# A change to a kernel

A Trainium2 kernel in Tile. Each change is traced through the code before it is run; then its result is given, and at the end why.

## The inputs

From the reference program:

~~~python
D_MODEL = 1024
BATCH = 1
SEQ = 1024
DEPTH = 2
CONV_WIDTH = D_MODEL // 2
CONV_KSIZE = 31
RWKV_WIDTH = D_MODEL // 2
RWKV_HEAD = 64
RWKV_HEADS = RWKV_WIDTH // RWKV_HEAD
W_LORA = 64
A_LORA = 32
RWKV_IN = 3 * RWKV_WIDTH + 2 * (W_LORA + A_LORA)
EVEN_COLS = 3 * CONV_WIDTH + RWKV_IN + RWKV_WIDTH
GLA_HEADS = 4
GLA_DK = D_MODEL // 2
GLA_DV = D_MODEL
GLA_HK = GLA_DK // GLA_HEADS
GLA_HV = GLA_DV // GLA_HEADS
GLA_RANK = 16
GLA_TAU = 16.0
GLA_CHUNK = 64
ODD_COLS = 2 * GLA_DK + 2 * GLA_DV + 2 * GLA_RANK
DEEPNORM_ALPHA = (2 * DEPTH) ** 0.25
DEEPNORM_BETA = (8 * DEPTH) ** -0.25
LN_EPS = 1e-5
RWKV_GN_EPS = 64e-5
RMS_EPS = 1e-6
kernel_name = "hybrid_conv_rwkv7_gla_deepnorm_encoder"
_first_inputs = setup_inputs
_narrow_inputs = setup_inputs
~~~

The reference program's inputs, by name, type and shape:

~~~text
x: float32 [1, 1024, 1024]
l0_w_in: float32 [1024, 3776]
l0_conv_w: float32 [31, 512]
l0_conv_b: float32 [512]
l0_conv_ln_g: float32 [512]
l0_conv_ln_b: float32 [512]
l0_mu_shift: float32 [1728]
l0_w0: float32 [2, 512]
l0_w_up: float32 [2, 64, 512]
l0_a0: float32 [2, 512]
l0_a_up: float32 [2, 32, 512]
l0_k_k: float32 [512]
l0_k_a: float32 [512]
l0_r_k: float32 [8, 64]
l0_gn_g: float32 [512]
l0_gn_b: float32 [512]
l0_w_out: float32 [1024, 1024]
l0_ln_g: float32 [1024]
l0_ln_b: float32 [1024]
l1_w_in: float32 [1024, 3104]
l1_g_up: float32 [2, 16, 512]
l1_g_bias: float32 [2, 512]
l1_norm_g: float32 [1024]
l1_w_out: float32 [1024, 1024]
l1_ln_g: float32 [1024]
l1_ln_b: float32 [1024]
~~~

## The kernel

This version passes the check below. Parts that the changes do not touch are left out, as marked.

~~~python
import math
import numpy as np
import concourse.bass as bass
import concourse.tile as tile
from concourse import mybir
F32 = mybir.dt.float32
F32R = mybir.dt.float32r
U32 = mybir.dt.uint32
AF = mybir.ActivationFunctionType
ALU = mybir.AluOpType
PSUM = bass.MemoryType.PSUM
DRAM = bass.MemoryType.DRAM
P = 128
T = 1024
D = 1024
KT = D // P
CW = 512
NT = CW // P
KS = 31
HALO = KS // 2
ROWS = [slice(0, 64), slice(64, 128)]
LN_EPS = 1e-5
GN_EPS = 64e-5
RMS_EPS = 1e-6
ALPHA = 4.0 ** 0.25
CD = 0.5 * math.exp(-0.5)
L = 64
SLOTS = 7
SLOTS_X = 4
NCH = T // L
ZR = 96
V_MU = 0
V_MUL = 12
V_CB = 14
V_CG = 18
V_CLB = 22
V_KK = 26
V_KA = 30
V_RK = 34
V_GG = 38
V_GB = 42
V_NG = 46
V_CWT = 54
V_N = V_CWT + 4 * KS
C_ID = 0
C_MS = 128
C_IND = 256
C_SC = 384
C_KM = 896
C_YM = 960
C_N = 1088
D_SG = 0
D_ML = 512
D_MU = 640
D_N = 768
GH = 4
HV = 256
RANK = 16
R2 = 2 * RANK
GR = 3 * R2 + 2
def prog(tc, I, out, dbg=None):
    nc = tc.nc
    V, SP = nc.vector, nc.sync
    E = {"dbg": dbg}
    cp = tc.alloc_tile_pool(name="const", bufs=1, reuse_waits="tile")
    dp = tc.alloc_tile_pool(name="scratch", bufs=1, space=DRAM)
    cst = cp.tile([P, C_N], F32, name="cst")
    vec = cp.tile([P, V_N], F32, name="vec")
    eps = cp.tile([P, 4], F32, name="eps")
# ... lines 70 to 73 left out
    E["dts"] = cp.tile([P, 2, NT, NCH], F32, name="dts")
    E["ab"] = dp.tile([NCH, P, 2, NT, L, 2], F32, name="abd")
    E["kr"] = dp.tile([NCH, P, 2, NT, 2, L], F32, name="krd")
    E["vt"] = dp.tile([2, T, CW], F32, name="vtd")
    E["bv"] = dp.tile([P, NT, T], F32, name="bvd")
    E["ga"] = dp.tile([P, NT, T], F32, name="gad")
    E["gb"] = dp.tile([P, NT, T], F32, name="gbd")
    E["y"] = dp.tile([NCH, P, 2, NT, L], F32, name="yd")
    E["cv"] = dp.tile([P, NT, T], F32, name="cvd")
    E["xa"] = dp.tile([T, D], F32, name="xad")
    E["x1"] = dp.tile([T, D], F32, name="x1d")
    E["v1"] = dp.tile([P, KT, HV], F32, name="v1d")
    xp = tc.alloc_tile_pool(name="x", bufs=1, side="right", reuse_waits="tile")
    fp = tc.alloc_tile_pool(name="fps", bufs=2, space=PSUM, side="right", reuse_waits="tile")
    fp2 = tc.alloc_tile_pool(name="fps2", bufs=2, space=PSUM, side="right", reuse_waits="tile")
    cvp = tc.alloc_tile_pool(name="conv", bufs=1, side="right", reuse_waits="tile")
    gate = phase_a(tc, I, E, xp, [fp, fp2], cvp)
    if dbg is not None and "stopA" in dbg:
        for n in ("kr", "bk", "vt", "bv", "dts"):
            if n in dbg:
                SP.dma_start(dbg[n], E[n])
    delta = Delta(tc, E, I["zero"], fp)
    bz = tc.alloc_tile_pool(name="bz", bufs=2, reuse_waits="tile")
    delta.solve(bz, 0)
    gate(FIRST)
    pw = tc.alloc_tile_pool(name="m0a", bufs=1, reuse_waits="tile")
    half = lambda h: Out(tc, E, I["wo0"][:, 0:NT, h * 512:h * 512 + 512], pw, "owa", 2)
    first = half(0)
    conv_norm(tc, E, lambda n: cvp.tile([P, NT, 2 * P], F32, name="c", tag=("up", "cv")[n % 2]))
# ... lines 103 to 112 left out
    with tc.high_priority():
        for n in range(EAGER):
            conv.tile(0, n, nc.vector)
    rest = list(range(EAGER, 2 * KT))
    def fill(m):
        for n in rest[:m]:
            conv.tile(n // KT, n % KT)
        del rest[:m]
    def between(s):
        if s in INV:
            delta.invert(INV[s], bz)
        fill(PER[s] if s < len(PER) else 0)
# ... lines 125 to 141 left out
    cp.release()
def mm3(nc, ps, lhs, rhs, first, last):
    (lh, ll), (rh, rl) = lhs, rhs
    nc.tensor.matmul(ps, lhsT=lh, rhs=rh, start=first, stop=False)
    nc.tensor.matmul(ps, lhsT=lh, rhs=rl, start=False, stop=False)
    nc.tensor.matmul(ps, lhsT=ll, rhs=rh, start=False, stop=last)
HEADS = [(4 + t, t, 8 + t) for t in range(NT)]
CONV = [(12 + t, 16 + t) for t in range(NT)]
GATES = [(20 + j,) for j in range(2 * NT)]
EARLY = [CONV[0], HEADS[0], CONV[1], HEADS[1], CONV[2], HEADS[2], CONV[3], HEADS[3]]
LATE = GATES
FIRST = 3
EAGER = 4
JFP = 8
INV = {0: 2, 2: 3}
PER = (0,2,2,2,2,2,2,1)
SHARE = 704
def phase_a(tc, I, E, xp, pools, cvp):
    nc = tc.nc
    PE, V, A, G, SP = nc.tensor, nc.vector, nc.scalar, nc.gpsimd, nc.sync
    ST = nc.sync
    cst, vec, ident = E["cst"], E["vec"], E["ident"]
    xh = xp.tile([P, KT, T], F32R, name="xh")
    xl = xp.tile([P, KT, T], F32R, name="xl")
    def load_w(src, m):
        res = []
        s3 = src.rearrange("p (k m) -> p k m", m=m)
        for k in range(0, KT, 4):
            w = xp.tile([P, 4, P], F32, name="w", tag="w", bufs=2)
            wh = xp.tile([P, 4, P], F32R, name="wh", tag="wh", bufs=4)
            wl = xp.tile([P, 4, P], F32R, name="wl", tag="wl", bufs=4)
            SP.dma_start(w[:, :, :m], s3[:, k:k + 4])
            split(nc, wh[:, :, :m], wl[:, :, :m], w[:, :, :m], nc.gpsimd if k else nc.vector)
            res.append((wh, wl))
        return res, m
    todo = [(I["w0l"][d], ZR) for d in range(2)]
    for j in EARLY + LATE:
        todo += [(I["w0"][i], P) for i in j]
    ahead = []
    def fetch():
        if todo:
            ahead.append(load_w(*todo.pop(0)))
    def project():
        ws, m = ahead.pop(0)
        pools.append(pools.pop(0))
        res = [pools[0].tile([P, 512], F32, name="ps", tag="ps") for h in range(2)]
        for k4, (wh, wl) in enumerate(ws):
            for h in range(2):
                for k in range(4):
                    xx = [x_[:, 4 * k4 + k, hs[h]] for x_ in (xh, xl)]
                    mm3(nc, res[h][:m], (wh[:, k, :m], wl[:, k, :m]), xx, 4 * k4 + k == 0, 4 * k4 + k == KT - 1)
        fetch()
        return res
    hs = [slice(0, 512), slice(512, 1024)]
    def conv(t):
        pss = project()
        up = cvp.tile([P, T + 2 * HALO], F32, name="up", tag="up")
        V.memset(up[:, 0:HALO], 0.0)
        V.memset(up[:, HALO + T:], 0.0)
        for h in range(2):
            A.activation(up[:, HALO + h * 512:HALO + h * 512 + 512], pss[h], AF.Tanh, scale=0.5)
        pss = project()
        for h in range(2):
            u = up[:, HALO + h * 512:HALO + h * 512 + 512]
            V.scalar_tensor_tensor(u, u, 1.0, pss[h], ALU.add, ALU.mult)
        return t, up
    def taps(t, up):
        w = lambda i: vec[:, V_CWT + t * KS + i:V_CWT + t * KS + i + 1]
        cv = cvp.tile([P, T], F32, name="cv", tag="cv")
        V.tensor_scalar(cv, up[:, 0:T], w(0), vec[:, V_CB + t:V_CB + t + 1], ALU.mult, ALU.add)
        for i in range(1, KS):
            V.scalar_tensor_tensor(cv, up[:, i:i + T], w(i), cv, ALU.mult, ALU.add)
        ST.dma_start(E["cv"][:, t], cv)
    with (
        tc.tile_pool(name="a1", bufs=1, reuse_waits="tile") as p1,
        tc.tile_pool(name="a2", bufs=2, reuse_waits="tile") as p2,
        tc.tile_pool(name="atr", bufs=4, space=PSUM, reuse_waits="tile") as pt,
    ):
        fetch()
        for k in range(KT):
            xs = p1.tile([P, T], F32, name="xs", tag=("zk", "zr", "zv", "kk")[k % 4], bufs=2)
# ... lines 223 to 229 left out
        uwh = p1.tile([P, 2, CW], F32R, name="uwh")
        uwl = p1.tile([P, CW], F32R, name="uwl")
        uah = p1.tile([P, CW], F32R, name="uah")
        ual = p1.tile([P, CW], F32R, name="ual")
        us = p1.tile([P, 2, CW], F32, name="us", tag="zk", bufs=2)
# ... lines 235 to 238 left out
        us = p1.tile([P, CW], F32, name="us", tag="zr", bufs=2)
        SP.dma_start(us, I["aup"])
        split(nc, uah, ual, us)
        omu = p1.tile([P, 14], F32, name="omu")
        hmu = p1.tile([P, 14], F32, name="hmu")
        ka2 = p1.tile([P, 4], F32, name="ka2")
        oka2 = p1.tile([P, 4], F32, name="oka2")
        rk2 = p1.tile([P, NT], F32, name="rk2")
        one = p1.tile([P, P], F32R, name="one")
# ... lines 248 to 252 left out
        wa = p1.tile([P, 2, 2, NT], F32, name="wa")
# ... lines 254 to 257 left out
        def by_head(src, name):
            hi = p2.tile([P, 512], F32R, name="hh", tag="ta")
            lo = p2.tile([P, 512], F32R, name="hl", tag="b")
            split(nc, hi, lo, src, G)
            ps = pt.tile([P, 512], F32, name=name, tag="pt")
            PE.matmul(ps, lhsT=one, rhs=hi, start=True, stop=False)
            PE.matmul(ps, lhsT=one, rhs=lo, start=False, stop=True)
            return ps
        def shifted(pss, m, col, dst):
            z = p2.tile([P, T + 2], F32, name="z", tag="z")
            V.memset(z[:m, 0:1], 0.0)
            V.memset(z[:m, T + 1:T + 2], 0.0)
            for h in range(2):
                A.copy(z[:m, 1 + h * 512:513 + h * 512], pss[h][:m])
            A.activation(dst, z[:m, 1:T + 1], AF.Copy, scale=omu[:m, col:col + 1])
            sm = p2.tile([P, T], F32, name="sm", tag="sm", bufs=1)
            G.tensor_tensor(sm[:m], z[:m, 0:T], z[:m, 2:T + 2], ALU.add)
            V.scalar_tensor_tensor(dst, sm[:m], hmu[:m, col:col + 1], dst, ALU.mult, ALU.add)
        low = [p1.tile([P, T], F32R, name=f"low{d}") for d in range(2)]
        loa = p1.tile([P, T], F32R, name="loa")
        for d in range(2):
            pss = project()
            lo = p2.tile([ZR, T], F32, name="lo", tag="kms", bufs=2)
            shifted(pss, ZR, V_MUL + d, lo)
            A.activation(lo[0:64], lo[0:64], AF.Tanh)
            hi = low[d][0:64] if d == 0 else p2.tile([64, T], F32R, name="hi", tag="sm", bufs=1)
# ... lines 284 to 287 left out
            ah = p2.tile([ZR, T], F32R, name="ah", tag="kms", bufs=2)
# ... lines 289 to 291 left out
        def heads(t):
            zs = []
            for j, nm in ((4, "k"), (0, "r"), (8, "v")):
                pss = project()
                z = p1.tile([P, T], F32, name="z" + nm, tag="z" + nm, bufs=2)
                shifted(pss, P, V_MU + j + t, z)
                zs.append(z)
                if nm == "k":
                    kk = p1.tile([P, T], F32, name="kk", tag="kk", bufs=2)
# ... lines 301 to 307 left out
                if nm == "v":
                    zr = p2.tile([P, T], F32, name="zr", tag="kms", bufs=2)
                    G.tensor_copy(zr, z[:, ::-1])
                    for d, zd in enumerate((z, zr)):
                        dst = E["vt"][d].rearrange("(n p) (e q c) -> p n e q c", p=P, e=2, c=64)
                        for h in range(2):
                            ps = pt.tile([P, 4, P], F32, name="pvt", tag="pt")
                            for n in range(4):
                                PE.transpose(ps[:, n, :], zd[:, (4 * h + n) * P:(4 * h + n + 1) * P], ident)
                            vt = p2.tile([P, 4, 2, 64], F32, name="vt", tag="vt")
# ... lines 318 to 321 left out
            kms = p2.tile([P, T], F32, name="kms", tag="kms", bufs=2)
            c3 = lambda ap: ap.rearrange("p (n i) -> p n i", i=L)
            for d in range(2):
                rev = (lambda ap: ap) if d == 0 else (lambda ap: ap[:, ::-1])
                for h in range(2):
                    tk = hs[h] if d == 0 else hs[1 - h]
                    nn = slice(8 * h, 8 * h + 8)
                    b = p2.tile([P, 512], F32, name="b", tag="b")
                    ta = p2.tile([P, 512], F32, name="ta", tag="ta")
# ... lines 331 to 335 left out
                    ):
                        ps = pt.tile([P, 512], F32, name="plo", tag="pt")
# ... lines 338 to 342 left out
                    e = p2.tile([P, 8, L + 1], F32, name="e", tag="e")
# ... lines 344 to 347 left out
                    km = p2.tile([P, 512], F32, name="km", tag="km") if d else kms[:, tk]
                    A.activation(km, ta, AF.Identity, scale=ka2[:, t:t + 1], bias=oka2[:, t:t + 1])
                    G.tensor_tensor(km, km, rev(k[:, tk]), ALU.mult)
                    ab = p2.tile([P, 8, L, 2], F32, name="ab", tag="ab", bufs=1)
                    kr = p2.tile([P, 8, 2, L], F32, name="kr", tag="kr", bufs=1)
# ... lines 353 to 362 left out
        def bonus(t, kms, r, v):
            G.tensor_tensor(kms, kms, r, ALU.mult)
            A.activation(kms, kms, AF.Copy, scale=rk2[:, t:t + 1])
            for h in range(2):
                ps = by_head(kms[:, hs[h]], "pbo")
                V.tensor_tensor(v[:, hs[h]], v[:, hs[h]], ps, ALU.mult)
            A.activation(v, v, AF.Identity, bias=vec[:, V_GB + t:V_GB + t + 1])
            ST.dma_start(E["bv"][:, t], v)
        def gate(j):
            dst = E["gb" if j >= NT else "ga"]
            pss = project()
            for h in range(2):
                g = cvp.tile([P, 512], F32, name="g", tag="g", bufs=2)
                A.activation(g, pss[h], AF.Silu if j >= NT else AF.Copy)
                ST.dma_start(dst[:, j % NT, hs[h]], g)
# ... lines 378 to 392 left out
class Delta:
    def __init__(self, tc, E, zero, fp):
        self.tc, self.E, self.zero, self.fp = tc, E, zero, fp
        pool = lambda **kw: tc.alloc_tile_pool(reuse_waits="tile", **kw)
        self.pi = pool(name="bi", bufs=1)
        self.pm = pool(name="bmm", bufs=2, space=PSUM)
        self.pools = [self.pm]
        self.batch, self.halves, self.spv, self.my = [], {}, {}, {}
    def close(self):
        for p in self.pools[::-1]:
            p.release()
    def solve(self, bz, b, now=True):
        self.batch.append(self.pi.tile([P, 4, 2, NT, L], F32, name=f"xa{b}"))
        for s in range(4 * b, 4 * b + 4):
            self.system(s, bz)
        if now:
            self.invert(b, bz)
    def system(self, s, bz):
        nc, E = self.tc.nc, self.E
        ab = bz.tile([P, 2, NT, L, 2], F32, name="ab1", tag="ab1", bufs=3)
        nc.sync.dma_start(ab, E["ab"][s])
        strict = E["cst"][:, C_MS:C_MS + 64].unsqueeze(1).broadcast_to([P, 2 * NT, L])
        ps = self.pm.tile([P, 2 * NT, L], F32, name="psa", tag="mm")
        for d in range(2):
            for t in range(NT):
                for e, rw in enumerate(ROWS):
                    nc.tensor.matmul(ps[ROWS[1 - e], d * NT + t], lhsT=ab[rw, d, t, :, 0], rhs=ab[rw, d, t, :, 1], start=True, stop=True)
        nc.vector.tensor_tensor(self.batch[s // 4][:, s % 4].rearrange("p d t i -> p (d t) i"), ps, strict, ALU.mult)
    def invert(self, bi, bz):
        nc = self.tc.nc
        V = nc.vector
        eng = nc.gpsimd if bi % 2 else V
        xa = self.batch[bi]
        z = bz.tile([P, 32, 32], F32, name="zi", tag="zi")
        xn = bz.tile([P, 32, 32], F32, name="xn", tag="xn")
# ... lines 428 to 433 left out
        for j in range(1, 31):
            tmp = bz.tile([P, 31 - j, j], F32, name="tmp", tag=f"tmp{bi % 2}")
# ... lines 436 to 445 left out
    def join(self, s):
        nc, pm = self.tc.nc, self.pm
        PE, A = nc.tensor, nc.scalar
        U = 2 * NT
# ... lines 450 to 452 left out
        ps = pool.tile([P, 2, U, 32], F32, name="pj", tag=tag)
# ... lines 454 to 464 left out
    def load(self, s):
        nc, E = self.tc.nc, self.E
        SP = nc.sync
        ab, kr, ls, rs = self.stacks[s % 2]
        f = lambda ap: ap.rearrange("p d t i -> p (d t) i")
        for e, rw in enumerate(ROWS):
            SP.dma_start(ab[rw, :, :, P - P * e:2 * P - P * e].rearrange("p d t c -> p (d t) c"),
                         E["ab"][s, rw].rearrange("p d t i w -> p (d t) (i w)"))
        for w in range(2):
            SP.dma_start(f(kr[:, :, :, 2 * w]), f(E["kr"][s, :, :, :, w]))
        copy = nc.scalar.copy if s < 2 else nc.gpsimd.tensor_copy
        for e, rw in enumerate(ROWS):
            copy(f(ls[rw, :, :, e, 64 - 64 * e:128 - 64 * e]), f(kr[rw, :, :, 0]))
            copy(f(rs[rw, :, :, e, 64:]), f(kr[rw, :, :, 2]))
    def operands(self, s):
        nc, E, pm = self.tc.nc, self.E, self.pm
        PE, V, A = nc.tensor, nc.vector, nc.scalar
# ... lines 482 to 484 left out
        kc = self.p2.tile([P, 2, NT, P], F32, name="kc", tag="kc", bufs=1)
        my = self.p2.tile([P, 2, NT, 2, P], F32, name="my", tag="my")
        self.my[s] = my
        causal = lambda r: cst[r, C_MS + 64:C_MS + 128].unsqueeze(1).broadcast_to([64, NT, 64])
        for d in range(2):
            ps = pm.tile([P, NT, P], F32, name="psb", tag="mm")
# ... lines 491 to 496 left out
            ps = pm.tile([P, NT, P], F32, name="psk", tag="mm")
# ... lines 498 to 501 left out
        for d in range(2):
            ps = pm.tile([P, NT, P], F32, name="psg", tag="mm")
# ... lines 504 to 511 left out
        for d in range(2):
            for h in range(2):
                ts = slice(2 * h, 2 * h + 2)
                ps = self.py.tile([P, 2, 2, P], F32, name="psm", tag="my")
# ... lines 516 to 522 left out
    def values(self, s):
        sp = self.p2.tile([P, 2, NT, 2, L], F32, name="spv", tag="spv")
        src = self.E["vt"].rearrange("d n (e t c) -> d n e t c", e=2, c=L)
        for d in range(2):
            for e in range(2):
                self.tc.nc.sync.dma_start(sp[ROWS[1 - e], d, :, e, :], src[d, s * L:s * L + L, e])
        self.spv[s] = sp
    def chain(self, s):
        nc = self.tc.nc
        PE, V, A = nc.tensor, nc.vector, nc.scalar
        my, spv = self.my.pop(s), self.spv.pop(s)
        heads = [(t, e) for t in range(NT) for e in range(2)]
        if s + 1 < NCH:
            for d in range(2):
                pf = self.pf.tile([P, NT, L], F32, name="pf", tag="pf")
# ... lines 538 to 542 left out
        yst = self.p2.tile([P, 2, NT, L], F32, name="yst", tag="yst", bufs=1)
        py = self.pf.tile([P, 2, NT, L], F32, name="py", tag="py", bufs=1)
# ... lines 545 to 551 left out
    def run(self, between):
        tc, V, A = self.tc, self.tc.nc.vector, self.tc.nc.scalar
        self.p2 = tc.alloc_tile_pool(name="b2", bufs=2, reuse_waits="tile", side="right")
        self.py = tc.alloc_tile_pool(name="bpy", bufs=2, space=PSUM, reuse_waits="tile")
        self.pf = tc.alloc_tile_pool(name="bpf", bufs=1, space=PSUM, reuse_waits="tile")
# ... lines 557 to 560 left out
        for i in range(2):
            ls = self.p2.tile([P, 2, NT, 2, P], F32, name=f"ls{i}", bufs=1)
            rs = self.p2.tile([P, 2, NT, 2, P], F32, name=f"rs{i}", bufs=1)
            ab = self.p2.tile([P, 2, NT, 2 * P], F32, name=f"ab{i}", bufs=1)
            kr = self.p2.tile([P, 2, NT, 3, L], F32, name=f"kr{i}", bufs=1)
# ... lines 566 to 592 left out
LNEXP = "natural_log_exp_and_others"
def rsqrt(nc, y, v, eps, pool):
    V, A = nc.vector, nc.scalar
    n = y.shape[-1]
    ve = pool.tile([P, n], F32, name="nve", tag="nve")
    t = pool.tile([P, n], F32, name="nt", tag="nt")
    V.tensor_scalar(ve, v, eps, None, ALU.add)
    A.activation(y, ve, AF.Ln)
    A.activation(y, y, AF.Exp, scale=-0.5)
    V.tensor_tensor(t, y, y, ALU.mult)
    V.scalar_tensor_tensor(t, t, -0.5, ve, ALU.mult, ALU.mult)
    V.scalar_tensor_tensor(y, t, 1.5, y, ALU.add, ALU.mult)
def conv_norm(tc, E, tile_c):
    nc = tc.nc
    PE, V, A, G, SP = nc.tensor, nc.vector, nc.scalar, nc.gpsimd, nc.sync
    vec, ident = E["vec"], E["ident"]
    fl = lambda ap: ap.rearrange("p t i -> p (t i)")
    with tc.tile_pool(name="cn", bufs=2, reuse_waits="tile") as pk, tc.tile_pool(name="cnp", bufs=2, space=PSUM, reuse_waits="tile") as pp:
        mv = pk.tile([P, KT, 2], F32, name="mv", bufs=1)
        rs = pk.tile([P, KT, 2], F32, name="rs", bufs=1)
        ct = pk.tile([P, KT, NT, P], F32, name="ct", bufs=1)
        for n in range(KT):
# ... lines 615 to 617 left out
            ps = pp.tile([P, NT, P], F32, name="pct", tag="ps")
# ... lines 619 to 621 left out
            st = pk.tile([P, 6], F32, name="st", tag="st")
# ... lines 623 to 628 left out
        for n in range(KT):
            tk = slice(n * P, n * P + P)
            ga = pk.tile([P, NT, P], F32, name="ga", tag="ga")
# ... lines 632 to 634 left out
            ps = pp.tile([P, NT, P], F32, name="pcb", tag="ps")
# ... lines 636 to 644 left out
            SP.dma_start(E["ga"][:, :, tk], c[:, :, half])
def split(nc, hi, lo, src, eng=None):
    nc.scalar.copy(hi, src)
    (eng or nc.vector).tensor_tensor(lo, src, hi.bitcast(F32), ALU.subtract)
class Out:
    def __init__(self, tc, E, w, pw, tag, stages=2, room=None):
        nc = tc.nc
        _, self.n, self.cols = w.shape
        self.tc, self.E = tc, E
        hs = [slice(h, h + 512) for h in range(0, self.cols, 512)]
        wh = pw.tile([P, self.n, self.cols], F32R, name=tag + "h", tag=tag + "h")
        wl = pw.tile([P, self.n - (room is not None), self.cols], F32R, name=tag + "l", tag=tag + "l")
        self.w = [[(wh[:, k, h], wl[:, k, h]) for h in hs] for k in range(self.n - (room is not None))]
        if room:
            self.w.append([(wh[:, self.n - 1, h], room.tile([P, 512], F32R, name="lor1")) for h in hs])
        for k in range(self.n):
            for i, h in enumerate(hs):
                ws = room.tile([P, 512], F32, name="gup") if room else pw.tile([P, 512], F32, name="ws", tag=tag + "s", bufs=stages)
                nc.sync.dma_start(ws, w[:, k, h])
                split(nc, *self.w[k][i], ws)
    def norm(self, rows, pw):
        self.lnr = pw.tile([P, 2, D], F32, name="lnr", bufs=1)
        self.tc.nc.sync.dma_start(self.lnr, rows.unsqueeze(0).broadcast_to([P, 2, D]))
    def add(self, lh, ll, resid, alpha, pk, pp, tag):
        nc = self.tc.nc
        x = pk.tile([P, self.cols], F32, name="xr", tag="xr", bufs=3)
        nc.sync.dma_start(x, resid)
        for h in range(0, self.cols, 512):
            hs = slice(h, h + 512)
            ps = pp.tile([P, 512], F32, name="po", tag=tag)
            for k in range(self.n):
                mm3(nc, ps, (lh(k), ll(k)), self.w[k][h // 512], k == 0, k == self.n - 1)
            nc.vector.scalar_tensor_tensor(x[:, hs], x[:, hs], alpha, ps, ALU.mult, ALU.add)
        return x
    def layernorm(self, x, pk, share=0):
        nc, E = self.tc.nc, self.E
        V, A, G = nc.vector, nc.scalar, nc.gpsimd
        st = pk.tile([P, 2, 6], F32, name="ost", tag="ost")
        mv = pk.tile([P, 4], F32, name="omv", tag="omv")
# ... lines 684 to 696 left out
class ConvHalf:
    def __init__(self, tc, I, E, fp, half, first):
        self.tc, self.I, self.E, self.fp, self.half, self.proj = tc, I, E, fp, half, [first]
        self.pk = tc.alloc_tile_pool(name="m0b", bufs=2, reuse_waits="tile")
    def tile(self, h, n, eng=None):
        nc, E, pk = self.tc.nc, self.E, self.pk
        if len(self.proj) == h:
            self.proj.append(self.half(h))
        tk, hs = slice(n * P, n * P + P), slice(h * 512, h * 512 + 512)
        c = pk.tile([P, NT, P], F32, name="ya", tag="c")
        nc.sync.dma_start(c, E["ga"][:, :, tk])
        lh = pk.tile([P, NT, P], F32R, name="lh", tag="lh")
        ll = pk.tile([P, NT, P], F32R, name="ll", tag="ll")
        split(nc, lh, ll, c, eng or nc.gpsimd)
        x = self.proj[h].add(lambda k: lh[:, k], lambda k: ll[:, k], self.I["x"][tk, hs], ALPHA, pk, self.fp, "ps")
        nc.sync.dma_start(E["xa"][tk, hs], x)
def mix0(tc, I, E, fp, delta):
    nc = tc.nc
    PE, V, A, G, SP = nc.tensor, nc.vector, nc.scalar, nc.gpsimd, nc.sync
# ... lines 716 to 718 left out
    wbp = tc.alloc_tile_pool(name="m0w", bufs=1, reuse_waits="tile")
    proj = Out(tc, E, I["wo0"][:, NT:], wbp, "owb", 2)
    def block(i, stage):
        res = [delta.pi.tile([P, KT, HV], F32R, name=f"blk{i}{j}", tag=f"xa{2 * i + j}") for j in range(2)]
        for k in range(0, KT, 2):
            w = stage()
            load = SP.dma_start(w, I["w1"][i].rearrange("p (k m) -> p k m", m=HV)[:, k:k + 2])
            if i:
                tc.keep_in_program_order(load)
            split(nc, res[0][:, k:k + 2], res[1][:, k:k + 2], w)
        return res
    vh, vl = block(0, lambda: wbp.tile([P, 2, HV], F32, name="ws", tag="owbs", bufs=2))
    pk = tc.alloc_tile_pool(name="m0c", bufs=2, reuse_waits="tile")
    cen = pk.tile([P, P], F32R, name="cen", bufs=1)
    V.scalar_tensor_tensor(cen, ind, -1.0 / 64, ident, ALU.mult, ALU.add)
    one = pk.tile([P, P], F32R, name="one", bufs=1)
    V.tensor_copy(one, ind)
    delta.close()
    x1p = tc.alloc_tile_pool(name="x1", bufs=1, side="right", reuse_waits="tile")
    x1 = [x1p.tile([P, KT, T], F32R, name=f"x1{i}") for i in "hl"]
    pp = tc.alloc_tile_pool(name="m0t", bufs=6, space=PSUM, reuse_waits="tile")
    tc.keep_in_program_order(A.preload_act_table_set(LNEXP))
    def load(n):
        tk = slice(n * P, n * P + P)
        y = pk.tile([P, NT, P], F32, name="yf", tag="yf", bufs=3)
        yb = pk.tile([P, NT, P], F32, name="yb", tag="yb")
        gb = pk.tile([P, NT, P], F32, name="gb", tag="gb")
        bv = pk.tile([P, NT, P], F32, name="bv", tag="bv")
        for c in range(2):
            cs = slice(c * L, c * L + L)
            SP.dma_start(y[:, :, cs], E["y"][2 * n + c, :, 0])
            SP.dma_start(yb[:, :, cs], E["y"][NCH - 2 - 2 * n + c, :, 1])
        SP.dma_start(gb, E["gb"][:, :, tk])
        SP.dma_start(bv, E["bv"][:, :, tk])
        return y, yb, gb, bv
    def by_head(m, src, name):
        hi, lo = (wbp.tile([P, NT * P], F32R, name=nm, tag="owbs", bufs=2) for nm in ("hi", "lo"))
        split(nc, hi, lo, src)
        ps = fp.tile([P, 512], F32, name=name, tag="ps")
        PE.matmul(ps, lhsT=m, rhs=hi, start=True, stop=False)
        PE.matmul(ps, lhsT=m, rhs=lo, start=False, stop=True)
        return ps
    def rwkv(y, yb, gb, bv):
        lh = pk.tile([P, NT, P], F32R, name="lh", tag="lh", bufs=3)
        ll = pk.tile([P, NT, P], F32R, name="ll", tag="ll", bufs=3)
# ... lines 764 to 768 left out
        A.activation(fl(yb), pv, AF.Ln, scale=1.0 / 64, bias=E["eps_gn"])
        A.activation(yb, yb, AF.Exp, scale=-0.5)
# ... lines 771 to 776 left out
    def turn(n, x):
        tk = slice(n * P, n * P + P)
        for h in range(2):
            pt = pp.tile([P, NT, P], F32, name="px", tag="ps")
            for k in range(NT):
                PE.transpose(pt[:, k], x[:, (4 * h + k) * P:(4 * h + k + 1) * P], ident)
            split(nc, x1[0][:, 4 * h:4 * h + 4, tk], x1[1][:, 4 * h:4 * h + 4, tk], pt)
    lp = tc.alloc_tile_pool(name="l1c", bufs=2, reuse_waits="tile", side="right")
    gup = [lp.tile([GR, CW], F32R, name="gup") for d in range(2)]
    lor = [lp.tile([GR, 512], F32R, name="lor1") for h in range(2)]
    wv = tc.alloc_tile_pool(name="m0v", bufs=2, reuse_waits="tile", side="right")
    wr2 = wv.tile([P, KT, 2 * R2], F32R, name="wr2", bufs=1)
    def weights():
        wr = wv.tile([P, KT, R2], F32, name="wr", tag="w1")
        tc.keep_in_program_order(SP.dma_start(wr, I["w1l"].rearrange("p (k m) -> p k m", m=R2)))
        A.copy(wr2[:, :, 0:R2], wr)
        V.tensor_tensor(wr2[:, :, R2:], wr, wr2[:, :, 0:R2].bitcast(F32), ALU.subtract)
        for d in range(2):
            gs = wv.tile([GR, CW], F32, name="gs", tag="w1")
            SP.dma_start(gs, I["gup"][:, d])
            A.copy(gup[d], gs)
            V.tensor_tensor(gup[d][2 * R2:GR - 1], gs[2 * R2:GR - 1], gup[d][2 * R2:GR - 1].bitcast(F32), ALU.subtract)
            V.memset(lor[d][3 * R2:].bitcast(F32), 1.0)
    def low(n0, n1):
        tk = slice(n0 * P, n1 * P)
        m = tk.stop - tk.start
        ps = pp.tile([P, 512], F32, name="psl", tag="ps")
# ... lines 804 to 809 left out
        t = wv.tile([R2, 512], F32, name="lt", tag="w1")
# ... lines 811 to 819 left out
    def values(n):
        tk = slice(n * P, n * P + P)
        ps = pp.tile([P, HV], F32, name="psv", tag="ps")
        for k in range(KT):
            mm3(nc, ps, (x1[0][:, k, tk], x1[1][:, k, tk]), (vh[:, k], vl[:, k]), k == 0, k == KT - 1)
        v = wv.tile([P, HV], F32, name="v", tag="v")
        A.copy(v, ps)
        SP.dma_start(E["v1"][:, n], v)
    proj.norm(I["ln0"], wv)
    order = [3, 4, 2, 5, 1, 6, 0, 7]
    loaded = [load(n) for n in order[:2]]
    ahead = []
    def step(i):
        if i < KT:
            ahead.append(rwkv(*loaded.pop(0)))
        if i + 2 < KT:
            loaded.append(load(order[i + 2]))
# ... lines 837 to 839 left out
    for i, n in enumerate(order):
# ... lines 841 to 848 left out
        if i == 2:
            kq = block(1, lambda: wv.tile([P, 2, HV], F32, name="w1", tag="w1"))
# ... lines 851 to 867 left out
def layer1(tc, I, E, x1, x1p, start, out):
    nc = tc.nc
    PE, V, A, G, SP = nc.tensor, nc.vector, nc.scalar, nc.gpsimd, nc.sync
    vec, ident = E["vec"], E["ident"]
    x1h, x1l = x1
    hs = [slice(0, 512), slice(512, 1024)]
    lp, gup, lor, kq, first = start
    wp = tc.alloc_tile_pool(name="g1w", bufs=2, side="right", reuse_waits="tile")
    pp = tc.alloc_tile_pool(name="g1p", bufs=3, space=PSUM, reuse_waits="tile")
    o = None
    todo = [(I["w1"][i], HV) for i in range(2, 3 * GH)]
    ahead = [kq]
    def fetch():
        if not todo:
            return
        src, m = todo.pop(0)
        wh = wp.tile([P, KT, HV], F32R, name="w1h", tag="w1h")
        wl = wp.tile([P, KT, HV], F32R, name="w1l", tag="w1l")
        for k in range(0, KT, 2):
            w = wp.tile([P, 2, HV], F32, name="w1", tag="w1")
            SP.dma_start(w, src.rearrange("p (k m) -> p k m", m=m)[:, k:k + 2])
            split(nc, wh[:, k:k + 2], wl[:, k:k + 2], w)
        ahead.append((wh, wl))
    def project(w, j):
        wh, wl = w
        js = slice(j * P, j * P + P)
        for h in range(2):
            ps = pp.tile([P, 512], F32, name="ps1", tag="ps1")
            for k in range(KT):
                mm3(nc, ps, (wh[:, k, js], wl[:, k, js]), (x1h[:, k, hs[h]], x1l[:, k, hs[h]]), k == 0, k == KT - 1)
            yield h, ps
    pz = tc.alloc_tile_pool(name="g1z", bufs=1, space=PSUM, reuse_waits="tile")
    def gates(t):
        w = ahead.pop(0)
        for j in range(2):
            for h, ps in project(w, j):
                g = wp.tile([P, NT, P], F32, name="g1", tag="w1")
                A.activation(g.rearrange("p n i -> p (n i)"), ps, AF.Silu)
                pt = pz.tile([P, NT, P], F32, name="pot", tag="z")
                ob = o[:, t, 4 * h:4 * h + 4, j * P:j * P + P]
                for n in range(NT):
                    PE.transpose(pt[:, n], ob[:, n], ident)
                V.scalar_tensor_tensor(ob, pt, vec[:, V_NG + 2 * t + j:V_NG + 2 * t + j + 1], g, ALU.mult, ALU.mult)
        fetch()
    with (
        tc.tile_pool(name="g1b", bufs=2, side="right", reuse_waits="tile") as pb,
        tc.tile_pool(name="g1q", bufs=4, space=PSUM, reuse_waits="tile") as pq,
    ):
# ... lines 916 to 922 left out
        def decays(t):
            res = []
            for d in range(2):
                b = pb.tile([P, T], F32, name="b1", tag="b1", bufs=4)
                rev = (lambda ap: ap) if d == 0 else (lambda ap: ap[:, ::-1])
                for h in range(2):
                    ps = pz.tile([P, 512], F32, name="pz", tag="z")
                    PE.matmul(ps, lhsT=gup[d][:, t * P:t * P + P], rhs=lor[h], start=True, stop=True)
                    bh = b[:, hs[h]]
                    A.activation(bh, ps, AF.Abs)
                    A.activation(bh, bh, AF.Exp, scale=-1.0)
                    A.activation(bh, bh, AF.Ln, bias=1.0)
                    V.scalar_tensor_tensor(bh, ps, 0.0, bh, ALU.min, ALU.subtract)
                    V.tensor_tensor_scan(rev(bh), sg, rev(bh), 0.0, ALU.mult, ALU.add)
                mid, end = (63, 127) if d == 0 else (64, 0)
                bm = pb.tile([P, 2, KT], F32, name="bm", tag="bm", bufs=4)
                V.tensor_copy(bm[:, 0], n3(b)[:, :, mid])
                V.tensor_tensor(n3(b), n3(b), bm[:, 0].unsqueeze(2).broadcast_to([P, KT, P]), ALU.subtract)
                nxt = slice(1, KT) if d == 0 else slice(0, KT - 1)
                cur = slice(0, KT - 1) if d == 0 else slice(1, KT)
                V.tensor_tensor(bm[:, 1, cur], n3(b)[:, cur, end], bm[:, 0, nxt], ALU.add)
                A.activation(bm[:, 1, cur], bm[:, 1, cur], AF.Exp, scale=1.0 / 16)
                res.append((b, bm[:, 1]))
            return res
        def inputs(t):
            vt = pb.tile([P, KT, HV], F32, name="vt1", tag="vt1")
            if t == 0:
                SP.dma_start(vt, E["v1"])
            else:
                wh, wl = ahead.pop(0)
            for m in range(NT if t else 0):
                ps = pp.tile([P, 2, HV], F32, name="psv", tag="ps1")
                for i in range(2):
                    tk = slice((2 * m + i) * P, (2 * m + i + 1) * P)
                    for k in range(KT):
                        mm3(nc, ps[:, i], (x1h[:, k, tk], x1l[:, k, tk]), (wh[:, k], wl[:, k]), k == 0, k == KT - 1)
                A.copy(vt[:, 2 * m:2 * m + 2], ps)
            if t:
                fetch()
            w = ahead.pop(0)
            zk = pb.tile([P, T], F32, name="zk1", tag="zk1", bufs=1)
            zq = pb.tile([P, T], F32, name="zq1", tag="zq1", bufs=1)
            for h, ps in project(w, 0):
                A.copy(zk[:, hs[h]], ps)
            for h, ps in project(w, 1):
                A.activation(zq[:, hs[h]], ps, AF.Copy, scale=float(P) ** -0.5)
            if t:
                fetch()
            return vt, zk, zq
        def attend(t, dec, vt, zk, zq):
            qs, ks, Ss = [], [], []
            for d in range(2):
                b, _ = dec[d]
                eng = G if d else V
                e = pb.tile([P, T], F32, name="e1", tag="e1")
# ... lines 978 to 980 left out
                eng.tensor_tensor(e, zq, e, ALU.mult)
                qs.append(e)
                ks.append(b)
            for d in range(2):
                decay = dec[d][1]
                if d == 0:
                    S = o[:, t]
                elif t < GH - 1:
                    S = o[:, GH - 1]
                else:
                    S = pb.tile([P, KT, HV], F32, name="S1", tag="vt1")
                prev = None
                for h in (range(2) if d == 0 else range(1, -1, -1)):
                    pt = pq.tile([P, 4, P], F32, name="pkt", tag="q")
                    for n in range(4):
                        PE.transpose(pt[:, n], ks[d][:, (4 * h + n) * P:(4 * h + n + 1) * P], ident)
                    kt = pb.tile([P, 4, P], F32, name="kt1", tag="kt1", bufs=3)
                    A.copy(kt, pt)
                    for n in (range(4 * h, 4 * h + 4) if d == 0 else range(4 * h + 3, 4 * h - 1, -1)):
                        n1 = n + 1 if d == 0 else n - 1
                        if not 0 <= n1 < KT:
                            continue
                        pu = pq.tile([P, HV], F32, name="pu", tag="q")
                        PE.matmul(pu, lhsT=kt[:, n % 4], rhs=vt[:, n], start=True, stop=True)
                        if prev is None:
                            V.tensor_scalar(S[:, n1], pu, decay[:, n:n + 1], None, ALU.mult)
                        else:
                            V.tensor_tensor(S[:, n1], S[:, n], pu, ALU.add)
                            V.tensor_scalar(S[:, n1], S[:, n1], decay[:, n:n + 1], None, ALU.mult)
                        prev = n1
                Ss.append(S)
            ss = pb.tile([P, KT], F32, name="ss", tag="ss")
            for m in range(NT):
                psc = pq.tile([P, 2, 2, P], F32, name="psc1", tag="q")
                po = pq.tile([P, 2, HV], F32, name="po1", tag="q")
                for i in range(2):
                    tk = slice((2 * m + i) * P, (2 * m + i + 1) * P)
                    for d in range(2):
                        PE.matmul(psc[:, d, i], lhsT=ks[d][:, tk], rhs=qs[d][:, tk], start=True, stop=True)
                pr = pb.tile([P, 2, P], F32, name="pr", tag="pr")
                V.tensor_tensor(pr, psc[:, 0], two(ml), ALU.mult)
                V.copy_predicated(pr, two(mu), psc[:, 1])
                for i in range(2):
                    n = 2 * m + i
                    tk = slice(n * P, n * P + P)
                    terms = []
                    if n > 0:
                        terms.append((qs[0][:, tk], Ss[0][:, n]))
                    if n < KT - 1:
                        terms.append((qs[1][:, tk], Ss[1][:, n]))
                    terms.append((pr[:, i], vt[:, n]))
                    for j, (l_, r_) in enumerate(terms):
                        PE.matmul(po[:, i], lhsT=l_, rhs=r_, start=j == 0, stop=j == len(terms) - 1)
                for i in range(2):
                    n = 2 * m + i
                    A.activation(o[:, t, n], po[:, i], AF.Square, accum_out=ss[:, n:n + 1])
                V.tensor_copy(o[:, t, 2 * m:2 * m + 2], po)
            V.tensor_scalar(ss, ss, 1.0 / HV, None, ALU.mult)
            rsqrt(nc, ss, ss, RMS_EPS, pb)
            G.tensor_tensor(o[:, t], o[:, t], ss.unsqueeze(2).broadcast_to([P, KT, HV]), ALU.mult)
        dec = decays(0)
        args = inputs(0)
        first.release()
        op = tc.alloc_tile_pool(name="g1o", bufs=1, reuse_waits="tile")
        o = op.tile([P, GH, KT, HV], F32, name="o")
        for t in range(GH):
            nxt = decays(t + 1) if t + 1 < GH else None
            attend(t, dec, *args)
            if nxt:
                dec, args = nxt, inputs(t + 1)
    gates(0)
    gates(1)
    with tc.tile_pool(name="h1w", bufs=1, reuse_waits="tile") as pw:
        proj = Out(tc, E, I["wo1"], pw, "owc", room=lp)
        gates(2)
        gates(3)
# ... lines 1057 to 1061 left out
        with (
            tc.tile_pool(name="h1", bufs=1, side="right", reuse_waits="tile") as p1,
            tc.tile_pool(name="h2", bufs=2, side="right", reuse_waits="tile") as pk,
            tc.tile_pool(name="h1p", bufs=4, space=PSUM, reuse_waits="tile") as pp,
        ):
            tc.keep_in_program_order(A.preload_act_table_set(LNEXP))
            proj.norm(I["ln1"], p1)
            def parts(n):
                lh = pk.tile([P, GH, 2, P], F32R, name="lh1", tag="lh1")
                ll = pk.tile([P, GH, 2, P], F32R, name="ll1", tag="ll1")
                split(nc, lh, ll, o[:, :, n].rearrange("p t (j i) -> p t j i", j=2))
                return lh, ll
# ... lines 1074 to 1087 left out
    def tiles(w):
        n = w.shape[1] // P
        return c(w.reshape(KT, P, n, P).transpose(2, 1, 0, 3).reshape(n, P, KT * P))
    def cols(v):
        return v.reshape(-1, P).T
# ... lines 1093 to 1151 left out
def kernel(**inputs):
    import concourse.bacc as bacc
    from concourse.bass_utils import run_bass_kernel_spmd
    nc = bacc.Bacc("TRN2", target_bir_lowering=False, num_devices=1)
    arrays = layout(inputs)
    I = {k: nc.dram_tensor(k, v.shape, F32, kind="ExternalInput").ap() for k, v in arrays.items()}
    out = nc.dram_tensor("out", (T, D), F32, kind="ExternalOutput").ap()
    with tile.TileContext(nc, schedule_with_timeline_sim=True) as tc:
        prog(tc, I, out)
    r = run_bass_kernel_spmd(nc, [arrays], core_ids=[0])
    return r.results[0]["out"].reshape(1, T, D)
~~~

## The check

Each version is built for the chip and then run in the instruction-level simulator with its race detector on. The run must end, and the outputs must be finite and agree with the reference within bounds. A version can fail by a data race, a semaphore race, a deadlock, NaN or inf, wrong values, a read of memory that it has not written, or a refusal by the build. The simulator fills memory that was never written with NaN and refuses most reads of bytes that still belong to an earlier tile. Tile gives a tile its slot at its first write; tiles of one tag take their slots in the order in which the code first writes them, while other ready work may be reordered; a deadlock over slots is found when the kernel is built. The race detector takes semaphore waits and drains, with what follows from them, as order. Queue order serves between TensorE's matmuls and transposes, except in the row-tile case below; on another engine it does not order a compute instruction's write after an earlier compute instruction's read, whatever the distance. It also counts as data races, when nothing orders them, two engines on one PSUM bank and 32-partition quadrant, reads included; two matmuls from different row tiles of one tiling mode into one bank and quadrant; and two Pool instructions in which different Q7 cores both read or both write the same 16 partitions, the cores being counted from each operand's start partition. A wait on an engine's compute instruction covers its earlier compute instructions. Most reads of SBUF or PSUM bytes last written under another tensor's name are refused, padding included.

## Change 1, to the kernel above

~~~diff
--- before.py
+++ after.py
@@ -94,7 +94,8 @@
                 SP.dma_start(dbg[n], E[n])
     delta = Delta(tc, E, I["zero"], fp)
     bz = tc.alloc_tile_pool(name="bz", bufs=2, reuse_waits="tile")
-    delta.solve(bz, 0)
+    with tc.high_priority():
+        delta.solve(bz, 0)
     gate(FIRST)
     pw = tc.alloc_tile_pool(name="m0a", bufs=1, reuse_waits="tile")
     half = lambda h: Out(tc, E, I["wo0"][:, 0:NT, h * 512:h * 512 + 512], pw, "owa", 2)
@@ -875,7 +876,7 @@
     wp = tc.alloc_tile_pool(name="g1w", bufs=2, side="right", reuse_waits="tile")
     pp = tc.alloc_tile_pool(name="g1p", bufs=3, space=PSUM, reuse_waits="tile")
     o = None
-    todo = [(I["w1"][i], HV) for i in range(2, 3 * GH)]
+    todo = [(I["w1"][i], HV) for i in (3, 2, 5, 4, 7, 6, *range(2 * GH, 3 * GH))]
     ahead = [kq]
     def fetch():
         if not todo:
@@ -945,20 +946,6 @@
                 res.append((b, bm[:, 1]))
             return res
         def inputs(t):
-            vt = pb.tile([P, KT, HV], F32, name="vt1", tag="vt1")
-            if t == 0:
-                SP.dma_start(vt, E["v1"])
-            else:
-                wh, wl = ahead.pop(0)
-            for m in range(NT if t else 0):
-                ps = pp.tile([P, 2, HV], F32, name="psv", tag="ps1")
-                for i in range(2):
-                    tk = slice((2 * m + i) * P, (2 * m + i + 1) * P)
-                    for k in range(KT):
-                        mm3(nc, ps[:, i], (x1h[:, k, tk], x1l[:, k, tk]), (wh[:, k], wl[:, k]), k == 0, k == KT - 1)
-                A.copy(vt[:, 2 * m:2 * m + 2], ps)
-            if t:
-                fetch()
             w = ahead.pop(0)
             zk = pb.tile([P, T], F32, name="zk1", tag="zk1", bufs=1)
             zq = pb.tile([P, T], F32, name="zq1", tag="zq1", bufs=1)
@@ -968,8 +955,27 @@
                 A.activation(zq[:, hs[h]], ps, AF.Copy, scale=float(P) ** -0.5)
             if t:
                 fetch()
-            return vt, zk, zq
+            return zk, zq
+        def values(t):
+            v = [pb.tile([P, KT, HV], F32R, name=f"v1{i}", tag=f"v1{i}", bufs=1) for i in "hl"]
+            if t == 0:
+                for n in range(0, KT, 2):
+                    w = wp.tile([P, 2, HV], F32, name="v1", tag="w1")
+                    SP.dma_start(w, E["v1"][:, n:n + 2])
+                    split(nc, v[0][:, n:n + 2], v[1][:, n:n + 2], w)
+                return v
+            wh, wl = ahead.pop(0)
+            for m in range(NT):
+                ps = pp.tile([P, 2, HV], F32, name="psv", tag="ps1")
+                for i in range(2):
+                    tk = slice((2 * m + i) * P, (2 * m + i + 1) * P)
+                    for k in range(KT):
+                        mm3(nc, ps[:, i], (x1h[:, k, tk], x1l[:, k, tk]), (wh[:, k], wl[:, k]), k == 0, k == KT - 1)
+                split(nc, v[0][:, 2 * m:2 * m + 2], v[1][:, 2 * m:2 * m + 2], ps)
+            fetch()
+            return v
         def attend(t, dec, vt, zk, zq):
+            vh, vl = vt
             qs, ks, Ss = [], [], []
             for d in range(2):
                 b, _ = dec[d]
@@ -983,30 +989,32 @@
                 ks.append(b)
             for d in range(2):
                 decay = dec[d][1]
-                if d == 0:
-                    S = o[:, t]
-                elif t < GH - 1:
-                    S = o[:, GH - 1]
+                if d == 0 or t < GH - 1:
+                    S = [o[:, GH - 1 if d else t, n] for n in range(KT)]
                 else:
-                    S = pb.tile([P, KT, HV], F32, name="S1", tag="vt1")
+                    S = []
+                    for z in ("zk1", "zq1"):
+                        room = pb.tile([P, 4, HV], F32, name="S1", tag=z, bufs=1)
+                        S += [room[:, n] for n in range(4)]
                 prev = None
                 for h in (range(2) if d == 0 else range(1, -1, -1)):
                     pt = pq.tile([P, 4, P], F32, name="pkt", tag="q")
                     for n in range(4):
                         PE.transpose(pt[:, n], ks[d][:, (4 * h + n) * P:(4 * h + n + 1) * P], ident)
-                    kt = pb.tile([P, 4, P], F32, name="kt1", tag="kt1", bufs=3)
-                    A.copy(kt, pt)
+                    kh = pb.tile([P, 4, P], F32R, name="kh1", tag="kh1")
+                    kl = pb.tile([P, 4, P], F32R, name="kl1", tag="kl1")
+                    split(nc, kh, kl, pt)
                     for n in (range(4 * h, 4 * h + 4) if d == 0 else range(4 * h + 3, 4 * h - 1, -1)):
                         n1 = n + 1 if d == 0 else n - 1
                         if not 0 <= n1 < KT:
                             continue
                         pu = pq.tile([P, HV], F32, name="pu", tag="q")
-                        PE.matmul(pu, lhsT=kt[:, n % 4], rhs=vt[:, n], start=True, stop=True)
+                        mm3(nc, pu, (kh[:, n % 4], kl[:, n % 4]), (vh[:, n], vl[:, n]), True, True)
                         if prev is None:
-                            V.tensor_scalar(S[:, n1], pu, decay[:, n:n + 1], None, ALU.mult)
+                            V.tensor_scalar(S[n1], pu, decay[:, n:n + 1], None, ALU.mult)
                         else:
-                            V.tensor_tensor(S[:, n1], S[:, n], pu, ALU.add)
-                            V.tensor_scalar(S[:, n1], S[:, n1], decay[:, n:n + 1], None, ALU.mult)
+                            V.tensor_tensor(S[n1], S[n], pu, ALU.add)
+                            V.tensor_scalar(S[n1], S[n1], decay[:, n:n + 1], None, ALU.mult)
                         prev = n1
                 Ss.append(S)
             ss = pb.tile([P, KT], F32, name="ss", tag="ss")
@@ -1017,20 +1025,19 @@
                     tk = slice((2 * m + i) * P, (2 * m + i + 1) * P)
                     for d in range(2):
                         PE.matmul(psc[:, d, i], lhsT=ks[d][:, tk], rhs=qs[d][:, tk], start=True, stop=True)
-                pr = pb.tile([P, 2, P], F32, name="pr", tag="pr")
+                pr = pb.tile([P, 2, P], F32, name="pr", tag="pr", bufs=1)
                 V.tensor_tensor(pr, psc[:, 0], two(ml), ALU.mult)
                 V.copy_predicated(pr, two(mu), psc[:, 1])
+                ph = pb.tile([P, 2, P], F32R, name="ph", tag="ph")
+                pl = pb.tile([P, 2, P], F32R, name="pl", tag="pl")
+                split(nc, ph, pl, pr)
                 for i in range(2):
                     n = 2 * m + i
                     tk = slice(n * P, n * P + P)
-                    terms = []
-                    if n > 0:
-                        terms.append((qs[0][:, tk], Ss[0][:, n]))
-                    if n < KT - 1:
-                        terms.append((qs[1][:, tk], Ss[1][:, n]))
-                    terms.append((pr[:, i], vt[:, n]))
-                    for j, (l_, r_) in enumerate(terms):
-                        PE.matmul(po[:, i], lhsT=l_, rhs=r_, start=j == 0, stop=j == len(terms) - 1)
+                    terms = [(d, n) for d in range(2) if 0 <= n + 2 * d - 1 < KT]
+                    for j, (d, n) in enumerate(terms):
+                        PE.matmul(po[:, i], lhsT=qs[d][:, tk], rhs=Ss[d][n], start=j == 0, stop=False)
+                    mm3(nc, po[:, i], (ph[:, i], pl[:, i]), (vh[:, n], vl[:, n]), not terms, True)
                 for i in range(2):
                     n = 2 * m + i
                     A.activation(o[:, t, n], po[:, i], AF.Square, accum_out=ss[:, n:n + 1])
@@ -1039,7 +1046,7 @@
             rsqrt(nc, ss, ss, RMS_EPS, pb)
             G.tensor_tensor(o[:, t], o[:, t], ss.unsqueeze(2).broadcast_to([P, KT, HV]), ALU.mult)
         dec = decays(0)
-        args = inputs(0)
+        args = values(0), *inputs(0)
         first.release()
         op = tc.alloc_tile_pool(name="g1o", bufs=1, reuse_waits="tile")
         o = op.tile([P, GH, KT, HV], F32, name="o")
@@ -1047,7 +1054,8 @@
             nxt = decays(t + 1) if t + 1 < GH else None
             attend(t, dec, *args)
             if nxt:
-                dec, args = nxt, inputs(t + 1)
+                zs = inputs(t + 1)
+                dec, args = nxt, (values(t + 1), *zs)
     gates(0)
     gates(1)
     with tc.tile_pool(name="h1w", bufs=1, reuse_waits="tile") as pw:
~~~

### Trace

1. Hunks in order.
 - `delta.solve(bz, 0)` goes under `tc.high_priority()` (tags `xa0`, `ab1`, `mm`, `zi`, `xn`, `tmp0`).
 - `todo` in `layer1` becomes 3,2,5,4,7,6,8..11.
 - `inputs` loses the v part and returns `zk, zq`.
 - New `values(t)`: tags `v1h`, `v1l` (bufs=1, F32R), staging in `wp` tag `w1`, PSUM tag `ps1`.
 - `attend`: S becomes a list of slices, with the last backward S in slots `zk1`/`zq1`; `kt1` becomes `kh1`/`kl1`; `pu` uses `mm3`.
 - `pr` gets bufs=1; new `ph`, `pl`; the terms are rewritten.
 - Call sites: `values(0), *inputs(0)`, then `inputs(t+1)` before `values(t+1)`.

2. Priority of `solve`. Could `SP.dma_start(ab, E["ab"][s])` overtake phase A's writes of `abd`? `abd` is a pool tile in DRAM, so the read depends on its writers, and priority only chooses among ready instructions. The tags are first used here, and later `invert(INV[s], bz)` tiles follow in code order. The PSUM tag `mm` has bufs=2; each `psa` is freed by the `strict` multiply, which needs nothing later. No cycle forms from the printed lines. Parts of `invert` and `prog` are left out and are not guessed at. `high_priority` already wraps `conv.tile`.

3. Weight order. `block(0)` is the v weight of head 0 and `block(1)` is `kq`. Before, `inputs(1)` popped index 2 as v and 3 as k/q. Now `inputs(1)` pops first and gets 3 for k/q; `values(1)` pops 2 as v. Heads 2 and 3 get 5,4 and 7,6; gates get 8..11. Each of `inputs(t)` and `values(t)` pops once and fetches once for t>0, as many as before. At t=0, `inputs(0)` pops `kq` without a fetch and `values(0)` pops nothing. The lookahead count is therefore unchanged, wherever the left-out lines 916–922 start it.

4. `values(0)`. Four trips load `[P,2,HV]` (2048 B) from `E["v1"][:, n:n+2]`, n=0,2,4,6, and split into `v1h`/`v1l`. The source was written by `SP.dma_start(E["v1"][:, n], v)` for all eight n, and the old code read the same tile. All eight blocks of both halves are written before any `mm3` reads them. Slots of `w1` (bufs=2) rotate behind earlier fetch loads; each load's slot is released by its split. No later tile is needed to free one.

5. `values(1..3)`. For m=0..3, `ps` is 2*256*4 = 2048 B, one bank. `split` has ScalarE copy from the bank, then VectorE subtract from the same bank. Do the two readers collide? The subtract takes `hi.bitcast(F32)` as input, so it waits for the copy. VectorE has one PSUM input and the other is SBUF, which the Trainium skill's PSUM page allows. With bufs=1, the writes for t+1 wait for the `mm3` readers of `attend(t)`. Those readers use `pq`, not `pp`, so three filled `ps1` banks cannot block them.

6. `kh`/`kl`. `pt` is `[P,4,P]`, one bank, split the same way. Per d there are two h trips, hence four pairs through two slots. The third pair waits for the `pu` matmuls of the first, which precede it in code. `mm3(..., True, True)` gives start on the first matmul and stop on the third: one whole group. Operands are `[128,128]` and `[128,256]`, all F32R, written as F32R by `split`.

7. S. For d=0, `o[:, t, n]`; for d=1 and t<3, `o[:, 3, n]`: same bytes as before. At t=3, d=1, two rooms of 4*256*4 = 4096 B take slots of `[P,T]` = 4096 B. Are `zk`, `zq` still needed then? `eng.tensor_tensor(e, zq, e, ALU.mult)` and the left-out preparation of `ks` come earlier; their release precedes the first write, and no `inputs(4)` follows. Backward writes are n1=6,5,4 in the `zq1` room and 3,2,1,0 in the `zk1` room. S[7] stays unwritten. Is it read? See the next step.

8. Terms. `0 <= n + 2*d - 1 < KT`: n=0 gives d=1 only; n=3 gives both; n=7 gives d=0 only. So Ss[1] is read at 0..6 and Ss[0] at 1..7, all written. The rebinding of `n` gives it the same value. `terms` is never empty, so `not terms` is False and `mm3` continues the group; its last matmul has stop=True. The group mixes F32 and F32R, but PSUM accumulates fp32. Groups i=0 and i=1 share a bank but run one after the other, so the second `first_mm` clears bits only after the first group has ended.

9. `pr`, bufs=1: the next m's `V.tensor_tensor(pr, ...)` waits for both readers in `split`. `ph`/`pl` are `[P,2,P]`, written whole. The `Square` write to `o[:, t, n]` waits for the matmul reading S[n] there.

10. Space. `g1b` change: vt1 16384 becomes v1h+v1l 16384; kt1 6144 becomes 8192; pr 2048 becomes 1024+2048+2048 = 5120. Growth is 5120 B. Sum per partition:
 - const: 4352+736+32+512 = 5632
 - o: 32768
 - x1: 65536
 - lp: 4*2048 = 8192
 - wp: 16384+16384+4096 = 36864
 - g1b: b1 16384, bm 256, v1 16384, zk1+zq1 8192, e1 8192, kh/kl 8192, pr/ph/pl 5120, small 192, i.e. 62912

 The total is 211904. The SBUF page gives about 208 KiB usable, about 212,800, leaving about 900 B. Before `op` exists, `delta.pi` holds four 8192 B tags, also 32768.

11. Does anything else live there? `sg`, `ml`, `mu` come from lines 916–922, left out. A new 3072 B tile (768 floats) in `pb` would give 214976 and overflow by about 2,100; a load over spent columns of `cst` (128..896 is exactly 768 wide) would add nothing. The printed lines do not decide. This remains open, not a finding.

12. F32R precision: a hi/lo split with three products is already used for every projection, so values should stay near the reference.

13. Weighing. No race, unwritten read, slot cycle or index fault is found. The riskiest new access is S in the `zk1`/`zq1` slots, closed by the earlier last reads of `zk`/`zq` and by the range test in `terms`. The one open risk is a build refusal for space, resting on unseen lines. The forecast is a pass, with H as the alternative.

Verdict before the run: it passes the check (chance of passing: 70 in 100).

### Result

The version passed the check.

## Why change 1 passed

A near version was refused by the build:

~~~text
ValueError: only gpsimd can initiate dmas that cast (dtypes that differ, or float32r to float32r), but attempted to cast in_=AP(tensor=Tile(name='vh_7973', shape=VecI64([128, 256]), dtype=dt.float32r, base_partition=0, manual_sbuf_range=None, manual_base_name=None, donated_from=None), offset=0, ap=[[256, 128], [1, 256]], const_val=None, runtime_checks=(), dep_tracking_offset=None) to out=AP(tensor=Tile(name='v1dh_78', shape=VecI64([128, 8, 256]), dtype=dt.float32r, base_partition=0, manual_sbuf_range=None, manual_base_name=None, donated_from=None), offset=768, ap=[[2048, 128], [1, 256]], const_val=None, runtime_checks=(), dep_tracking_offset=None)
  line 1166, in kernel: prog(tc, I, out)
[cut]
~~~

From that version to this one:

~~~diff
--- before.py
+++ after.py
@@ -83,5 +83,5 @@
     E["xa"] = dp.tile([T, D], F32, name="xad")
     E["x1"] = dp.tile([T, D], F32, name="x1d")
-    E["v1"] = [dp.tile([P, KT, HV], F32R, name=f"v1d{i}") for i in "hl"]
+    E["v1"] = dp.tile([P, KT, HV], F32, name="v1d")
     xp = tc.alloc_tile_pool(name="x", bufs=1, side="right", reuse_waits="tile")
     fp = tc.alloc_tile_pool(name="fps", bufs=2, space=PSUM, side="right", reuse_waits="tile")
@@ -95,5 +95,6 @@
     delta = Delta(tc, E, I["zero"], fp)
     bz = tc.alloc_tile_pool(name="bz", bufs=2, reuse_waits="tile")
-    delta.solve(bz, 0)
+    with tc.high_priority():
+        delta.solve(bz, 0)
     gate(FIRST)
     pw = tc.alloc_tile_pool(name="m0a", bufs=1, reuse_waits="tile")
@@ -823,8 +824,7 @@
         for k in range(KT):
             mm3(nc, ps, (x1[0][:, k, tk], x1[1][:, k, tk]), (vh[:, k], vl[:, k]), k == 0, k == KT - 1)
-        v = [wv.tile([P, HV], F32R, name=f"v{i}", tag=f"v{i}") for i in "hl"]
-        split(nc, *v, ps)
-        for i in range(2):
-            SP.dma_start(E["v1"][i][:, n], v[i])
+        v = wv.tile([P, HV], F32, name="v", tag="v")
+        A.copy(v, ps)
+        SP.dma_start(E["v1"][:, n], v)
     proj.norm(I["ln0"], wv)
     order = [3, 4, 2, 5, 1, 6, 0, 7]
@@ -960,6 +960,8 @@
             v = [pb.tile([P, KT, HV], F32R, name=f"v1{i}", tag=f"v1{i}", bufs=1) for i in "hl"]
             if t == 0:
-                for i in range(2):
-                    SP.dma_start(v[i], E["v1"][i])
+                for n in range(0, KT, 2):
+                    w = wp.tile([P, 2, HV], F32, name="v1", tag="w1")
+                    SP.dma_start(w, E["v1"][:, n:n + 2])
+                    split(nc, v[0][:, n:n + 2], v[1][:, n:n + 2], w)
                 return v
             wh, wl = ahead.pop(0)
~~~

The place where it could most easily have broken is the hand-over of the head-0 values to `layer1` as F32R halves. The near version kept `E["v1"]` as two F32R DRAM tiles, and `SP.dma_start(E["v1"][i][:, n], v[i])` stored each F32R half into its tile. The build refused it: only gpsimd can start a DMA that casts, "float32r to float32r" included. The message names that pair: `vh_7973` into `v1dh_78`, at offset 768. The DMA page agrees: a float32r source is read as float32, so a float32r destination always casts, and a cast needs GpSimd.

In this version `E["v1"]` is one F32 tile, `v` and the staging `w` are F32, so both SP transfers move F32 to F32. The halves are made on chip by `split(nc, v[0][:, n:n + 2], v[1][:, n:n + 2], w)`. The near version's load `SP.dma_start(v[i], E["v1"][i])` had the same fault; the build stopped at the store.

The rest holds in the printed lines: the range test in `terms` never reads backward S[7], which is never written, and `split`'s subtract waits for the copy from the same PSUM bank.

The trace in hindsight. Steps 7 and 8 close the main new risk, S in the `zk1`/`zq1` slots. Step 4 follows the deciding load and names its F32 store, but never tests the DMA's dtypes. Step 5 holds: the `mm3` readers of `v1h`/`v1l` write `pq` tiles, so they need no `ps1` bank. The sum in step 10 recounts to 211904, leaving about 900 B under about 212,800. Steps 10 and 11 rest on left-out lines 916–922; the build's acceptance settles the space doubt. Steps 2 and 3 also lean on left-out parts, harmlessly.

To carry over. When split F32R halves must pass through DRAM, check both dtypes of every SP or ACT DMA: an F32R destination counts as a cast even from F32R, so move F32 and split after the load.
